# A change to a kernel

A Trainium2 kernel in Tile. Each change is traced through the code before it is run; then its result is given, and at the end why.

## The inputs

From the reference program:

~~~python
D_MODEL = 2048
BATCH = 1
SEQ = 512
DEPTH = 1
DEC_BATCH = 8
DEC_SEQ = 4
PAST_LEN = 2048
PAGE_SIZE = 128
HEAD_DIM = 64
D_CONV = D_MODEL // 2
N_HEADS = (D_MODEL // 2) // HEAD_DIM
D_ATTN = N_HEADS * HEAD_DIM
D_MIX = D_CONV + D_ATTN
CONV_A_WIDTH = 31
DIL_PATTERNS = ((128, 1), (512, 4), (2048, 16))
WIN_MAX = max(w for w, _ in DIL_PATTERNS)
ROPE_THETA = 10000.0
D_FF = 5632
FFN_CONV_WIDTH = 3
EPS = 1e-6
NEG_INF = -1e30
kernel_name = 'hymba_conformer_dilated_convffn_step'
_drawn_inputs = setup_inputs
def setup_inputs(seed: int = 0) -> dict:
    key = jax.random.key(seed)
    ks = jax.random.split(key, 26)
    def nrm(k, shape, s):
        return jax.random.normal(k, shape, jnp.float32) * s
    wb = min(WIN_MAX, PAST_LEN)
    L = DEPTH
    return {
        'x_prompt': nrm(ks[0], (BATCH, SEQ, D_MODEL), 1.0),
        'x_sample': nrm(ks[1], (DEC_BATCH, DEC_SEQ, D_MODEL), 1.0),
        'cache_win_k': nrm(ks[2], (L, DEC_BATCH, wb, N_HEADS, HEAD_DIM), 1.0),
        'cache_win_v': nrm(ks[3], (L, DEC_BATCH, wb, N_HEADS, HEAD_DIM), 1.0),
        'state_conv_a': nrm(ks[4], (L, DEC_BATCH, CONV_A_WIDTH - 1, D_CONV), 0.5),
        'state_ffn_conv': nrm(ks[5], (L, DEC_BATCH, FFN_CONV_WIDTH - 1, 2 * D_FF), 0.5),
        'c_prompt': nrm(ks[6], (BATCH, D_MODEL), 1.0),
        'c_sample': nrm(ks[7], (DEC_BATCH, D_MODEL), 1.0),
        'norm_mix_g': 1.0 + nrm(ks[8], (L, D_MODEL), 0.02),
        'norm_ffn_g': 1.0 + nrm(ks[9], (L, D_MODEL), 0.02),
        'w_ada': nrm(ks[10], (L, D_MODEL, 6 * D_MODEL), 0.5 * D_MODEL ** -0.5),
        'b_ada': nrm(ks[11], (L, 6 * D_MODEL), 0.02),
        'w_in': nrm(ks[12], (L, D_MODEL, 2 * D_CONV + 3 * D_ATTN), D_MODEL ** -0.5),
        'conv_a_w': nrm(ks[13], (L, CONV_A_WIDTH, D_CONV), CONV_A_WIDTH ** -0.5),
        'conv_a_b': nrm(ks[14], (L, D_CONV), 0.02),
        'ln_a_g': 1.0 + nrm(ks[15], (L, D_CONV), 0.02),
        'ln_a_b': nrm(ks[16], (L, D_CONV), 0.02),
        'q_norm_g': 1.0 + nrm(ks[17], (L, HEAD_DIM), 0.02),
        'k_norm_g': 1.0 + nrm(ks[18], (L, HEAD_DIM), 0.02),
        'w_out': nrm(ks[19], (L, D_MIX, D_MODEL), D_MIX ** -0.5),
        'w_up': nrm(ks[20], (L, D_MODEL, 2 * D_FF), D_MODEL ** -0.5),
        'ffn_conv_w': nrm(ks[21], (L, FFN_CONV_WIDTH, 2 * D_FF), FFN_CONV_WIDTH ** -0.5),
        'ffn_conv_b': nrm(ks[22], (L, 2 * D_FF), 0.02),
        'w_down': nrm(ks[23], (L, D_FF, D_MODEL), D_FF ** -0.5),
    }
def setup_inputs(seed=0):
    import zlib
    import numpy as np
    out = dict(_drawn_inputs(seed))
    spreads = {}
    factors = {'norm_mix_g': 2.77,
     'norm_ffn_g': 2.921,
     'conv_a_b': 8.0,
     'ln_a_g': 8.0,
     'ln_a_b': 8.0,
     'q_norm_g': 8.0,
     'k_norm_g': 2.839,
     'ffn_conv_b': 8.0}
    for name, (base, spread) in spreads.items():
        noise = np.random.default_rng([zlib.crc32(name.encode()), seed]).standard_normal(out[name].shape)
        drawn = base * np.exp(spread * noise) if base else spread * noise
        out[name] = __import__('jax').numpy.asarray(drawn.astype(out[name].dtype))
    for name, factor in factors.items():
        out[name] = (out[name] * factor).astype(out[name].dtype)
    return out
~~~

## The kernel

This version passes the check below. Parts that the changes do not touch are left out, as marked.

~~~python
from collections import deque
from contextlib import ExitStack
from functools import partial
from itertools import chain
import numpy as np
import concourse.bass as bass
import concourse.tile as tile
from concourse import mybir
F32 = mybir.dt.float32
F32R = mybir.dt.float32r
AF = mybir.ActivationFunctionType
ALU = mybir.AluOpType
AX = mybir.AxisListType
PSUM = bass.MemoryType.PSUM
P = 128
D = 2048
KT = D // P
SEQ = 512
DB = 8
DT = 4
HALF = 272
HP = 256
HS = 16
N_HEADS = 16
HD = 64
NP = N_HEADS // 2
DC = 1024
CT = DC // P
W_CONV = 31
D_FF = 5632
FT = D_FF // P
UT = 2 * FT
PAST = 2048
EPS = 1e-6
NEG = -1e30
PATTERNS = ((128, 1), (512, 4), (2048, 16))
NOLD = 896
NKEY = NOLD + DB * DT
USEG = 2 + SEQ
UW = USEG + DB * (2 + DT)
UN = UW - 2
CHUNK = 4
NCHUNK = FT // CHUNK
RAW_W = 3
RAW_S = 4
W_BUFS = 5
T_BUFS = 4
RATE = 2.3
FRATE = 4
TAPS = 4
SIDE2 = 4
PLAN = "a1 h2 a2 h3 a3 h4 a4 h5 a5 a6 a7 h6 m s q7 n v7"
RAW_G = 7
XN = 3
NFIRST = 8
FIRST = ((0, 1), (1, 1), (2, 2), (4, 4), (8, 4), (12, 4))
ADA_STAGES = ([(k, 16 + k, n) for k, n in FIRST] + [(32, 36, 4), (40, 44, 4)] +
              [(48 + k, 64 + k, 4) for k in (0, 4, 8, 12)] + [(80, 84, 4), (88, 92, 4)])
D2D = (PAST - DT) * DC // 8
OFF_IDENT, OFF_ONES, OFF_BLK = 0, 128, 256
OFF_HMASK = 384
C_SMALL = 392
C_ROPE = 2 * 2 * HALF
C_PM = 4 * P
C_SM = NKEY
def sample_positions():
    pos = np.arange(PAST)
    keep = (pos >= PAST - 512) | (pos % 16 < DT)
    return pos[keep]
def log_mult(delta):
    m = np.zeros(delta.shape, np.int64)
    for window, dil in PATTERNS:
        m += (delta >= 0) & (delta <= window) & (delta % dil == 0)
    return np.where(m > 0, 8.0 * np.log(np.maximum(m, 1)), NEG).astype(np.float32)
def token_positions():
    s = np.tile(PAST + np.arange(DT), DB // 2)
    return np.concatenate([np.arange(256), s, np.arange(256, 512), s])
def constants():
    small = np.zeros((P, C_SMALL), np.float32)
    small[:, OFF_IDENT:OFF_IDENT + P] = np.eye(P)
    small[:, OFF_ONES:OFF_ONES + P] = 1.0
    small[:, OFF_BLK:OFF_BLK + P] = np.kron(np.eye(2), np.ones((HD, HD)))
    rows = np.arange(P)
    small[:, OFF_HMASK:OFF_HMASK + 8] = ((rows // DT) % 8)[:, None] == np.arange(8)[None, :]
    half = HD // 2
    inv = np.float32(10000.0) ** (-np.arange(half, dtype=np.float32) / np.float32(half))
    ang = inv.astype(np.float32)[:, None] * token_positions().astype(np.float32)[None, :]
    cos, sin = np.cos(ang).astype(np.float32), np.sin(ang).astype(np.float32)
    rope = np.concatenate([np.tile(cos, (4, 1)), np.tile(np.concatenate([-sin, sin]), (2, 1))], axis=1)
    q = np.arange(P)
    pm = np.concatenate([log_mult(128 * (3 - b) + q[:, None] - q[None, :]) for b in range(4)], axis=1)
    t = rows % DT
    old = log_mult(PAST + t[:, None] - sample_positions()[None, :])
    b = rows // 16
    kb, kt = np.arange(DB * DT) // DT, np.arange(DB * DT) % DT
    new = np.where(b[:, None] == kb[None, :], log_mult(t[:, None] - kt[None, :]), np.float32(NEG))
    sm = np.concatenate([old, new], axis=1)
    return small, rope.astype(np.float32), pm.astype(np.float32), sm.astype(np.float32)
def build(ctx, tc, A):
    nc = tc.nc
    def pool(name, bufs=1, space=None, side=None, to=ctx):
        kw = {"name": name, "bufs": bufs}
        if space is not None:
            kw["space"] = space
        if side is not None:
            kw["side"] = side
        return to.enter_context(tc.tile_pool(**kw))
    pers = pool("pers")
    wp = pool("wp")
    hlp = pool("hlp")
    halfp = pool("halfp", bufs=2)
    ps_main = pool("ps_main", bufs=2, space=PSUM)
    def f32(p, shape, name, **kw):
        return p.tile(shape, F32, name=name, **kw)
    def main_ps():
        return ps_main.tile([P, 2, 512], F32, name="acc")
    def halves(t):
        return t[:, :, 0:HALF]
    def pv(t):
        return t[:, :, 0:HP]
    def sv(t):
        return t[:, :, HP:HALF]
    def sv4(t):
        return t[:, :, HP:HALF].rearrange("p c (b t) -> p c b t", t=DT)
    def strided(view, dims):
        return bass.AP(view.tensor, view.offset, [list(view.ap[0])] + dims)
    def per_batch(ap):
        return ap.rearrange("p (c b o) -> p c b o", c=2, o=1).broadcast_to([P, 2, DB // 2, DT])
# ... lines 129 to 131 left out
    nc.scalar.dma_start(small, A["c_small"])
    ident = small[:, OFF_IDENT:OFF_IDENT + P]
    ones = small[:, OFF_ONES:OFF_ONES + P]
    blk = small[:, OFF_BLK:OFF_BLK + P]
# ... lines 136 to 151 left out
    def raw_tile():
        return wp.tile([P, 1024], F32, name="raw_s", bufs=RAW_S)
    def load_w(src):
        raw = wp.tile([P, 1024], F32, name="raw_w", bufs=RAW_W)
        ins = nc.sync.dma_start(raw, src).ins
        return raw.rearrange("p (u a m) -> p u a m", u=2, m=P), ins
    def split_w(r3):
        hi = wp.tile([P, 4, P], F32R, name="whi", bufs=3)
        lo = wp.tile([P, 4, P], F32R, name="wlo", bufs=3)
        pace[0] = split(hi, lo, r3)
        return hi, lo
    def mm3(out, whi, wlo, xhi, xlo, start, stop):
        prods = ((whi, xhi), (whi, xlo), (wlo, xhi))
        for i, (w, x) in enumerate(prods):
            for c in range(2):
                nc.tensor.matmul(out[:, c, 0:HALF], lhsT=w, rhs=x[:, c, :],
                                 start=start and i == 0, stop=stop and i == 2)
    def mm_unit(out, src, xhi, xlo, k0, start, stop):
        raw, ins = load_w(src)
        for u in range(2):
            hi, lo = split_w(raw[:, u])
            tick(TAPS)
            for a in range(4):
                k = 4 * u + a
                mm3(out, hi[:, a, :], lo[:, a, :], xhi[:, k0 + k], xlo[:, k0 + k],
                    start and k == 0, stop and k == 7)
        return ins
    def mm_pair_unit(outs, src, xhi, xlo, k0, start, stop):
        raw, _ = load_w(src)
        for u in range(2):
            hi, lo = split_w(raw[:, u])
            for a in range(4):
                k = 2 * u + a // 2
                mm3(outs[a % 2], hi[:, a, :], lo[:, a, :], xhi[:, k0 + k], xlo[:, k0 + k],
                    start and k == 0, stop and k == 3)
    def run(*gens):
        for g in gens:
            for _ in g:
                pass
    background = deque()
    pend = [iter(())]
    heads = set()
    pace = [None]
    credit = [0.0]
    def tick(n):
        credit[0] = min(credit[0] + n, len(background))
        while credit[0] >= 1:
            credit[0] -= 1
            with tc.issue_after(pace[0]):
                background.popleft()()
    def interleave(main, side, rate):
        due = 0.0
        for n, _ in enumerate(main):
            if n % 2:
                next(pend[0], None)
            due += rate
            while due >= 1.0:
                due -= 1.0
                next(side, None)
    def ada_stage(psp, tmp, s, get=None):
        get = get or raw_tile
        t_a, t_b, n = ADA_STAGES[s]
        groups, w = min(4, 2 * n), P * max(1, n // 2)
        per = 1024 // (groups * w)
        ps = psp.tile([P, 512], F32, name="x", bufs=1)
        for i in range(KT // per):
            t = get()
            nc.sync.dma_start(t, A[f"w_ada{s}"][i])
            for k in range(per):
                kt = per * i + k
                for j in range(groups):
                    c = w * (groups * k + j)
                    nc.tensor.matmul(ps[32 * j:32 * j + 9, 0:w], lhsT=silc[:, kt, :], rhs=t[:, c:c + w],
                                     start=kt == 0, stop=kt == KT - 1)
            yield
        st = tmp.tile([P, 256], F32, name="ast", bufs=1)
        nc.gpsimd.memset(st[:, 0:w], 0.0)
        for j in range(groups):
            nc.scalar.copy(st[32 * j:32 * j + 9, 0:w], ps[32 * j:32 * j + 9, 0:w])
        pt = psp.tile([P, 512], F32, name="m")
        ns, nj = w // P, groups // 2
        for q in range(ns):
            nc.tensor.transpose(pt[:, q * P:(q + 1) * P], st[:, q * P:(q + 1) * P], ident)
        pt_v = pt[:, 0:w].rearrange("p (s j x) -> p j s x", s=ns, x=32)
        for u, t0 in enumerate((t_a, t_b)):
            nc.vector.tensor_tensor(
                modT[:, t0:t0 + n, :].rearrange("p (j s) r -> p j s r", j=nj),
                pt_v[:, nj * u:nj * u + nj, :, 0:9],
                b_ada[:, t0:t0 + n].rearrange("p (j s o) -> p j s o", j=nj, o=1).broadcast_to([P, nj, ns, 9]),
                op=ALU.add)
    def scale_fold(base, gains, k0, n):
        m = modT[:, base + k0:base + k0 + n, :]
        nc.vector.scalar_tensor_tensor(
            m, m, 1.0, gains[:, k0:k0 + n].rearrange("p (k o) -> p k o", o=1).broadcast_to([P, n, 9]),
            op0=ALU.add, op1=ALU.mult)
    def wtile(tmp):
        return tmp.tile([P, 2, HALF], F32, name="w", bufs=W_BUFS)
    def newton(dst, r, v, tmp, add, mul):
        a = wtile(tmp)
        nc.vector.scalar_tensor_tensor(a, v, add, r, op0=ALU.add, op1=ALU.mult)
        nc.vector.scalar_tensor_tensor(a, a, mul, r, op0=ALU.mult, op1=ALU.mult)
        nc.vector.scalar_tensor_tensor(dst, a, 1.5, r, op0=ALU.add, op1=ALU.mult)
    def rstd_from(ps, n, tmp, dst):
        r = wtile(tmp)
        nc.scalar.activation(r, halves(ps), AF.Ln, bias=eps_t[:, 0:1], scale=1.0 / n)
        nc.scalar.activation(r, r, AF.Exp, scale=-0.5)
        newton(dst, r, halves(ps), tmp, n * EPS, -0.5 / n)
    def sumsq(acc, src, tmp, first):
        if first:
            nc.scalar.activation(acc, src, AF.Square)
        else:
            sq = wtile(tmp)
            nc.scalar.activation(sq, src, AF.Square)
            nc.vector.tensor_tensor(acc, acc, sq, op=ALU.add)
    def ones_sum(ps, w, src, start=True, stop=True):
        for c in range(2):
            nc.tensor.matmul(ps[:, c, 0:HALF], lhsT=w, rhs=src[:, c, :], start=start, stop=stop)
    def modulated(xk, rstd, sc, sh, hi, lo, xn):
        nc.vector.tensor_tensor(xn, xk, rstd, op=ALU.mult)
        nc.scalar.activation(pv(xn), pv(xn), AF.Identity, bias=modT[:, sh, 0:1], scale=modT[:, sc, 0:1])
        nc.vector.tensor_tensor(sv4(xn), sv4(xn), per_batch(modT[:, sc, 1:9]), op=ALU.mult)
        nc.vector.tensor_tensor(sv4(xn), sv4(xn), per_batch(modT[:, sh, 1:9]), op=ALU.add)
        nc.scalar.copy(hi, xn)
        nc.vector.tensor_tensor(lo, xn, hi.bitcast(F32), op=ALU.subtract)
    def gated_add(dst, ps, gate, tmp):
        nc.vector.scalar_tensor_tensor(pv(dst), pv(ps), modT[:, gate, 0:1], pv(dst),
                                       op0=ALU.mult, op1=ALU.add)
        t = tmp.tile([P, 2, HS], F32, name="tg", bufs=2)
        nc.vector.tensor_tensor(t.rearrange("p c (b t) -> p c b t", t=DT), sv4(ps),
                                per_batch(modT[:, gate, 1:9]), op=ALU.mult)
        nc.vector.tensor_tensor(sv(dst), sv(dst), t, op=ALU.add)
    def split(hi, lo, src):
        nc.scalar.copy(hi, src)
        return nc.vector.tensor_tensor(lo, src, hi.bitcast(F32), op=ALU.subtract).ins
    def hl_tiles():
        return (hlp.tile([P, KT, 2, HALF], F32R, name="hhi"), hlp.tile([P, KT, 2, HALF], F32R, name="hlo"))
    def half_tile():
        return halfp.tile([P, 8, 2, HALF], F32, name="half")
    mid = ctx.enter_context(ExitStack())
    psm = pool("psm", bufs=3, space=PSUM, to=mid)
    with tc.issue_after(silu_ins):
        nc.scalar.preload_act_table_set("natural_log_exp_and_others")
    b1 = mid.enter_context(ExitStack())
    wk = pool("wk", bufs=4, to=b1)
    w_in = A["w_in"]
    rope = f32(wk, [P, 2, 2, HALF], "rope", bufs=1)
    pm = f32(wk, [P, C_PM], "pm", bufs=1)
    mixO = mixA = asum = None
    qs = f32(pers, [P, NP, 2, HS], "qs")
    kn = f32(pers, [P, NP, 2, HS], "kn")
    vn = f32(pers, [P, NP, 2, HS], "vn")
    r1 = mid.enter_context(ExitStack())
    part = f32(pool("partp", to=r1, side="right"), [P, NFIRST, 2, HALF], "part")
    def qkr_tile():
        return wk.tile([P, 2, HALF], F32, name="qkr", bufs=4)
    xh = [half_tile(), half_tile()]
    run(ada_stage(psm, wk, 0))
    for i in range(4):
        nc.sync.dma_start(xh[i // 2][:, 4 * (i % 2):4 * (i % 2) + 4], A["xT"][:, 4 * i:4 * i + 4])
    ssum = qkr_tile()
    for k in range(12):
        sumsq(ssum, xh[k // 8][:, k % 8], wk, k == 0)
    rstd1 = qkr_tile()
    ps = main_ps()
    ones_sum(ps, ones, ssum, True, False)
    for k in range(12, KT):
        sq = wtile(wk)
        ins = nc.scalar.activation(sq, xh[k // 8][:, k % 8], AF.Square).ins
        ones_sum(ps, ones, sq, False, k == KT - 1)
    rstd_from(ps, D, wk, rstd1)
    hhi, hlo = hl_tiles()
    with tc.issue_after(ins):
        nc.scalar.dma_start(rope, A["c_rope"])
        nc.scalar.dma_start(pm, A["c_pm"])
    def first_tile(t, blocks, k0, n):
        ps = main_ps()
        for a, (hi, lo) in enumerate(blocks):
            mm3(ps, hi, lo, xhi_k(k0 + a), xlo_k(k0 + a), a == 0, a == n - 1)
        if k0 == 0:
            nc.scalar.copy(part[:, t], halves(ps))
        else:
            nc.vector.tensor_tensor(part[:, t], halves(ps), part[:, t], op=ALU.add)
    def xhi_k(k):
        return hhi[:, k]
    def xlo_k(k):
        return hlo[:, k]
    def first_tiles(s, k0, n):
        for g in range(n):
            raw, _ = load_w(A[f"w_in0_{s}"][g])
            for u in range(2):
                hi, lo = split_w(raw[:, u])
                for j in range(4 // n):
                    first_tile((8 // n) * g + (4 // n) * u + j,
                               [(hi[:, n * j + a, :], lo[:, n * j + a, :]) for a in range(n)], k0, n)
                yield
    for s, (k0, n) in enumerate(FIRST):
        scale_fold(SC1, g_mix, k0, n)
        for k in range(k0, k0 + n):
            modulated(xh[k // 8][:, k % 8], rstd1, SC1 + k, SH1 + k, hhi[:, k], hlo[:, k], wtile(wk))
        if s + 1 < len(FIRST):
            ada = ada_stage(psm, wk, s + 1)
            interleave(first_tiles(s, k0, n), ada, FRATE)
            run(ada)
        else:
            run(first_tiles(s, k0, n))
    mixO = half_tile()
    def qk_tile(src, n, dst_new, hp):
        sq = wtile(wk)
        nc.scalar.activation(sq, src, AF.Square)
        qg = wtile(wk)
        for s in range(4):
            a, b = 32 * s, 32 * (s ^ 1)
            nc.scalar.copy(qg[a:a + 32], src[b:b + 32])
        r = wtile(wk)
        ss = []
        for c in range(2):
            s_ps = psm.tile([P, 512], F32, name="m")
            nc.tensor.matmul(s_ps[:, 0:HALF], lhsT=blk, rhs=sq[:, c, :], start=True, stop=True)
            nc.scalar.activation(r[:, c], s_ps[:, 0:HALF], AF.Ln, bias=eps_t[:, 0:1], scale=1.0 / HD)
            ss.append(s_ps)
        nc.scalar.activation(r, r, AF.Exp, scale=-0.5)
        for c in range(2):
            nc.vector.scalar_tensor_tensor(sq[:, c], ss[c][:, 0:HALF], HD * EPS, r[:, c], op0=ALU.add, op1=ALU.mult)
        out = qkr_tile()
        nc.vector.scalar_tensor_tensor(out, src, qkg[:, n:n + 1], rope[:, 0], op0=ALU.mult, op1=ALU.mult)
        nc.vector.scalar_tensor_tensor(qg, qg, qkg[:, 2 + n:3 + n], rope[:, 1], op0=ALU.mult, op1=ALU.mult)
        nc.vector.scalar_tensor_tensor(sq, sq, -0.5 / HD, r, op0=ALU.mult, op1=ALU.mult)
        nc.vector.scalar_tensor_tensor(r, sq, 1.5, r, op0=ALU.add, op1=ALU.mult)
        nc.vector.tensor_tensor(out, out, qg, op=ALU.add)
        nc.vector.tensor_tensor(out, out, r, op=ALU.mult)
        nc.gpsimd.tensor_copy(dst_new[:, hp], sv(out))
        return out
    def attn_prompt(hp, qr, kr, vt):
        for qi in range(4):
            n = P * (qi + 1)
            pts = []
            sps = []
            for par in range(2):
                rows = slice(HD * par, HD * par + HD)
                s_ps = psm.tile([P, 512], F32, name="m")
                sps.append(s_ps)
                lq = qr[rows, qi // 2, P * (qi % 2):P * (qi % 2) + P]
                if qi == 3:
                    nc.tensor.matmul(s_ps, lhsT=lq, rhs=kr[rows, :, 0:HP], start=True, stop=True)
                else:
                    n0 = min(n, HP)
                    nc.tensor.matmul(s_ps[:, 0:n0], lhsT=lq, rhs=kr[rows, 0, 0:n0], start=True, stop=True)
                    if qi == 2:
                        nc.tensor.matmul(s_ps[:, HP:n], lhsT=lq, rhs=kr[rows, 1, 0:P], start=True, stop=True)
            for par, s_ps in enumerate(sps):
                p = wk.tile([P, 512], F32, name="t2k", bufs=T_BUFS)
                st = wk.tile([P, 3], F32, name="st", bufs=8)
                nc.vector.tensor_tensor_reduce(p[:, 0:n], s_ps[:, 0:n], pm[:, 512 - n:512], scale=1.0,
                                               scalar=-3.0e38, op0=ALU.add, op1=ALU.max, accum_out=st[:, 0:1])
                nc.scalar.mul(st[:, 1:2], st[:, 0:1], -0.125)
                nc.scalar.activation(p[:, 0:n], p[:, 0:n], AF.Exp, bias=st[:, 1:2], scale=0.125, accum_out=st[:, 2:3])
                nc.scalar.activation(st[:, 0:1], st[:, 2:3], AF.Ln)
                nc.scalar.activation(st[:, 0:1], st[:, 0:1], AF.Exp, scale=-1.0)
                nc.scalar.mul(p[:, 0:n], p[:, 0:n], st[:, 0:1])
                t_ps = psm.tile([P, 512], F32, name="m")
                for kj in range(qi + 1):
                    nc.tensor.transpose(t_ps[:, P * kj:P * kj + P], p[:, P * kj:P * kj + P], ident)
                pt = wk.tile([P, 512], F32, name="t2k", bufs=T_BUFS)
                nc.scalar.copy(pt[:, 0:n], t_ps[:, 0:n])
                pts.append(pt)
            o_ps = psm.tile([P, 512], F32, name="m")
            for kj in range(qi + 1):
                for par in range(2):
                    rows = slice(HD * par, HD * par + HD)
                    nc.tensor.matmul(o_ps[rows, 0:P], lhsT=vt[:, kj, rows],
                                     rhs=pts[par][:, P * kj:P * kj + P], start=kj == 0, stop=kj == qi,
                                     skip_group_check=True)
            nc.scalar.copy(mixO[:, hp, qi // 2, P * (qi % 2):P * (qi % 2) + P], o_ps[:, 0:P])
            yield
    def project(t):
        if t < 6:
            if t < 5:
                return part[:, t]
            nc.scalar.copy(mixA[:, 5], part[:, t])
            return mixA[:, 5]
        ps = main_ps()
        mm_unit(ps, w_in[t, 0], hhi, hlo, 0, True, False)
        yield
        mm_unit(ps, w_in[t, 1], hhi, hlo, 8, False, True)
        src = wtile(wk)
        nc.scalar.copy(src, halves(ps))
        yield
        return src
    early = {}
    def qk_pair(hp):
        src = yield from project(3 * hp)
        qr = qk_tile(src, 0, qs, hp)
        src = yield from project(3 * hp + 1)
        kr = qk_tile(src, 1, kn, hp)
        nc.scalar.dma_start(A["o_k_p"][hp], pv(kr))
        early[hp] = qr, kr
    def v_part(hp):
        vT = yield from project(3 * hp + 2)
# ... lines 450 to 452 left out
        vt = wk.tile([P, 4, P], F32, name="vt", bufs=1)
        t_ps = psm.tile([P, 512], F32, name="m")
        for kj in range(4):
            nc.tensor.transpose(t_ps[:, P * kj:P * kj + P],
                                vT[:, kj // 2, P * (kj % 2):P * (kj % 2) + P], ident)
        nc.scalar.copy(vt.rearrange("p a b -> p (a b)"), t_ps)
        pend[0] = attn_prompt(hp, *early[hp], vt)
        heads.add(hp)
        yield
    def qkv(hp):
        return chain(qk_pair(hp), v_part(hp))
    def finish_attention():
        yield from pend[0]
    def ada_rest(stages, psp, tmp):
        for s in stages:
            yield from ada_stage(psp, tmp, s)
    def gate_tile(ps_g):
        sig = wtile(wk)
        sig_ins = nc.scalar.activation(sig, halves(ps_g), AF.Sigmoid).ins
        with tc.issue_after(sig_ins):
            nc.scalar.preload_act_table_set("natural_log_exp_and_others")
        return sig
    def conv_tile(i, ps_v, sig, g_p=None, g_s=None):
        if g_p is None:
            g_p = r2p.tile([P, 30 + SEQ], F32, name="g_p", bufs=2)
            g_s = r2p.tile([P, DB, 30 + DT], F32, name="g_s", bufs=2)
# ... lines 479 to 485 left out
        def win(j):
            return g_p[:, j:j + SEQ].rearrange("p (c n) -> p c n", c=2)
        def tap(j):
            nc.vector.scalar_tensor_tensor(pa, win(j), cw[:, i, j:j + 1], pa, op0=ALU.mult, op1=ALU.add)
        def sample(c):
            pr = wk.tile([P, 4, DT, W_CONV + 1], F32, name="t2k", bufs=T_BUFS)
            win_s = strided(g_s[:, 4 * c:4 * c + 4, :], [[30 + DT, 4], [1, DT], [1, W_CONV]])
            taps = cw[:, i, 0:W_CONV].rearrange("p (a o j) -> p a o j", a=1, o=1).broadcast_to([P, 4, DT, W_CONV])
            nc.vector.tensor_tensor(pr[:, :, :, 0:W_CONV], win_s, taps, op=ALU.mult)
            nc.vector.tensor_reduce(sv4(acc)[:, c], pr[:, :, :, 0:W_CONV], axis=AX.X, op=ALU.add)
            if c:
                nc.vector.tensor_scalar(sv(acc), sv(acc), cw[:, i, W_CONV:W_CONV + 1], None, op0=ALU.add)
                nc.scalar.dma_start(A["o_ca_s"][i], g_s)
        nc.scalar.activation(pa, win(0), AF.Identity, bias=cw[:, i, W_CONV:W_CONV + 1], scale=cw[:, i, 0:1])
# ... lines 500 to 502 left out
        if i:
            background.append(lambda: nc.gpsimd.tensor_tensor(asum, acc, asum if i > 1 else mixA[:, 0], op=ALU.add))
    def conv_group(i):
        sig = None
        for t in (1, 0):
            ps = main_ps()
            for h in range(2):
                mm_unit(ps, w_in[24 + 2 * i + t, h], hhi, hlo, 8 * h, h == 0, h == 1)
                if h and t:
                    sig = gate_tile(ps)
                elif h:
                    conv_tile(i, ps, sig)
                yield
    hk = NOLD // 2
    def attn_sample(j):
        while not {2 * j, 2 * j + 1} <= set(early):
            yield
        qb = r2p.tile([P, DB, 2, 32], F32, name="qb")
        nc.gpsimd.memset(qb, 0.0)
        for n in range(2):
            for par in range(2):
                rows = slice(HD * par, HD * par + HD)
                for o in range(2):
                    col = 16 * o + (2 * n + par) * DT
                    nc.gpsimd.tensor_copy(qb.rearrange("p (b o) n x -> p b o n x", o=2)[rows, :, o, n, col:col + DT],
                                          qs[rows, 2 * j + n].rearrange("p c (b o t) -> p (c b) o t", o=2, t=DT)[:, :, o])
        p = r2p.tile([P, NKEY], F32, name="p")
        st = wk.tile([P, 6], F32, name="sst", bufs=2)
        for h in range(2):
            w = hk + 32 * h
            s_ps = psm.tile([P, 512], F32, name="x", bufs=1)
            for o in range(2):
                for n in range(2):
                    ks = []
                    for u in range(2):
                        t = raw_tile()
                        nc.sync.dma_start(t[:, 0:2 * hk], A["kT_c"][j, h, o, n, u])
                        ks += [t[:, 0:hk], t[:, hk:2 * hk]]
                    for g in range(4):
                        nc.tensor.matmul(s_ps[32 * g:32 * g + 32, 0:hk], lhsT=qb[:, 2 * g + o, n, :],
                                         rhs=ks[g], start=o == 0 and n == 0, stop=o == 1 and n == 1,
                                         skip_group_check=True)
                    if h:
                        for g in range(4):
                            nc.tensor.matmul(s_ps[32 * g:32 * g + 32, hk:w], lhsT=qb[:, 2 * g + o, n, :],
                                             rhs=kn[:, 2 * j + n].rearrange("p c n -> p (c n)"),
                                             start=False, stop=o == 1 and n == 1, skip_group_check=True)
                yield
            nc.vector.tensor_tensor_reduce(p[:, h * hk:h * hk + w], s_ps[:, 0:w], smk[:, h * hk:h * hk + w], scale=1.0,
                                           scalar=st[:, 0:1] if h else -3.0e38, op0=ALU.add, op1=ALU.max,
                                           accum_out=st[:, 2 * h:2 * h + 1])
        nc.vector.tensor_scalar(st[:, 3:4], st[:, 2:3], -0.125, None, op0=ALU.mult)
        nc.scalar.activation(p, p, AF.Exp, bias=st[:, 3:4], scale=0.125, accum_out=st[:, 4:5])
        nc.vector.reciprocal(st[:, 5:6], st[:, 4:5])
        nc.vector.tensor_scalar(p, p, st[:, 5:6], None, op0=ALU.mult)
        yield
        o_ps = psm.tile([P, 512], F32, name="x", bufs=1)
        for kt in range(8):
            w = P if kt < 7 else 32
            if kt == 4:
                while not {2 * j, 2 * j + 1} <= heads:
                    yield
                vnew = r2p.tile([DB * DT, 1, 256], F32, name="vnew")
                t_ps = psm.tile([P, 512], F32, name="m")
                for n in range(2):
                    nc.tensor.transpose(t_ps[0:32, P * n:P * n + P], vn[:, 2 * j + n].rearrange("p c n -> p (c n)"), ident)
                nc.scalar.copy(vnew[:, 0], t_ps[0:32, 0:256])
            if kt % 4 == 0:
                t_ps = psm.tile([P, 512], F32, name="m")
                for q in range(4):
                    wq = P if kt + q < 7 else 32
                    nc.tensor.transpose(t_ps[0:wq, P * q:P * q + P], p[:, P * (kt + q):P * (kt + q) + wq], ident)
                pT = wk.tile([P, 512], F32, name="t2k", bufs=T_BUFS)
                if kt == 0:
                    nc.scalar.copy(pT, t_ps)
                else:
                    nc.scalar.copy(pT[:, 0:384], t_ps[:, 0:384])
                    nc.scalar.copy(pT[0:32, 384:512], t_ps[0:32, 384:512])
            rhs = []
            for u in range(2):
                if kt < 7:
                    t = raw_tile()
                    nc.sync.dma_start(t, A["v_c"][j, kt, u])
                    rhs += [t[:, 0:512], t[:, 512:1024]]
                else:
                    rhs += [vnew.broadcast_to([DB * DT, 2, 256])] * 2
            for g in range(4):
                c0 = P * (kt % 4) + 32 * g
                nc.tensor.matmul(o_ps[32 * g:32 * g + 32, :], lhsT=pT[0:w, c0:c0 + 32], rhs=rhs[g],
                                 start=kt == 0, stop=kt == 7)
            yield
        om = wk.tile([P, 8, HD], F32, name="t2k", bufs=T_BUFS)
        nc.vector.tensor_tensor(om, o_ps.rearrange("p (h d) -> p h d", d=HD),
                                hmask.rearrange("p (h o) -> p h o", o=1).broadcast_to([P, 8, HD]), op=ALU.mult)
        od = wk.tile([P, HD], F32, name="t2k", bufs=T_BUFS)
        nc.vector.tensor_reduce(od, om.rearrange("p h d -> p d h"), axis=AX.X, op=ALU.add)
        t_ps = psm.tile([P, 512], F32, name="m")
        nc.tensor.transpose(t_ps[0:HD, 0:P], od, ident)
        src = t_ps[0:HD, 0:P].rearrange("p (c b n r t) -> p c b n r t", c=2, n=2, r=2, t=DT)
        for n in range(2):
            for par in range(2):
                nc.scalar.copy(sv4(mixO[HD * par:HD * par + HD, 2 * j + n]), src[:, :, :, n, par, :])
        yield
    mixA = half_tile()
    run(qkv(0))
    conv_tile(0, part[:, 7], gate_tile(part[:, 6]), mixA[:, 7].rearrange("p c n -> p (c n)")[:, 0:30 + SEQ],
              mixA[:, 6, 0].rearrange("p (b w) -> p b w", b=DB))
    run(qkv(1))
    r1.close()
    r2 = mid.enter_context(ExitStack())
    r2p = pool("r2", to=r2, side="right")
    smk = f32(r2p, [P, C_SM], "smk")
    asum = f32(r2p, [P, 2, HALF], "asum")
    nc.scalar.dma_start(smk, A["c_sm"])
    side = chain(ada_rest(range(6, 8), psm, wk), attn_sample(0), ada_rest(range(8, 10), psm, wk), attn_sample(1),
                 ada_rest(range(10, 12), psm, wk), attn_sample(2), ada_rest(range(12, 13), psm, wk), attn_sample(3))
    ln = {}
    def ln_mean():
        tick(len(background))
        ps = main_ps()
        ones_sum(ps, ones, asum)
        ln["mean"] = wtile(wk)
        nc.scalar.activation(ln["mean"], halves(ps), AF.Copy, scale=-1.0 / DC)
        yield
    def ln_var():
        ps = main_ps()
        for i in range(CT):
            nc.vector.tensor_tensor(mixA[:, i], mixA[:, i], ln["mean"], op=ALU.add)
            sq = wtile(wk)
            nc.scalar.activation(sq, mixA[:, i], AF.Square)
            ones_sum(ps, ones, sq, start=i == 0, stop=i == CT - 1)
        ln["rstd"] = wtile(wk)
        rstd_from(ps, DC, wk, ln["rstd"])
        yield
    def ln_apply():
        for i in range(CT):
            nc.vector.tensor_tensor(mixA[:, i], mixA[:, i], ln["rstd"], op=ALU.mult)
            ins = nc.scalar.activation(mixA[:, i], mixA[:, i], AF.Silu, bias=cw[:, i, W_CONV + 2:W_CONV + 3],
                                       scale=cw[:, i, W_CONV + 1:W_CONV + 2]).ins
        with tc.issue_after(ins):
            nc.scalar.preload_act_table_set("natural_log_exp_and_others")
        yield
    layer_norm = {"m": ln_mean, "s": ln_var, "n": ln_apply}
    steps = {"a": conv_group, "h": qkv, "q": qk_pair, "v": v_part}
    interleave(chain.from_iterable(steps[k[0]](int(k[1])) if len(k) > 1 else layer_norm[k]() for k in PLAN.split()), side, RATE)
    mhi, mlo = hl_tiles()
    for i in range(CT):
# ... lines 650 to 652 left out
    def gated(m, ps, tmp):
        gated_add(x2[m // 8][:, m % 8], ps, G1 + m, tmp)
    def first_pair(h, tmp):
        pss = [main_ps(), main_ps()]
        for q in range(2):
            mm_pair_unit(pss, A["w_out0"][2 * h + q], mhi, mlo, 8 * h + 4 * q, q == 0, q == 1)
            yield
        for j in range(2):
            gated(j, pss[j], tmp)
    def conv_half():
        yield from first_pair(0, wk)
        for m in range(2, 8):
            ps = main_ps()
            mm_unit(ps, A["w_out"][m, 0], mhi, mlo, 0, True, True)
            gated(m, ps, wk)
            yield
# ... lines 669 to 674 left out
    for i in range(CT):
        split(mhi[:, 8 + i], mlo[:, 8 + i], mixO[:, i])
    r2.close()
    b1.close()
    o1 = mid.enter_context(ExitStack())
    op = pool("op", bufs=4, to=o1)
    x2.append(half_tile())
    nc.scalar.dma_start(x2[1], A["xT"][:, 8:16])
    ssum2 = op.tile([P, 2, HALF], F32, name="ssum", bufs=1)
    def rest():
        yield from first_pair(1, op)
        for m in range(2):
            sumsq(ssum2, x2[0][:, m], op, m == 0)
        for m in range(2, KT):
            ps = main_ps()
            for h in range(1 if m < 8 else 0, 2):
                mm_unit(ps, A["w_out"][m, h], mhi, mlo, 8 * h, h == 0 or m < 8, h == 1)
                yield
            gated(m, ps, op)
            sumsq(ssum2, x2[m // 8][:, m % 8], op, False)
    def raw_g():
        return op.tile([P, 1024], F32, name="raw_g", bufs=RAW_G)
    run(rest())
    rstd2 = op.tile([P, 2, HALF], F32, name="rstd", bufs=1)
    ps = main_ps()
# ... lines 700 to 702 left out
    for k in range(KT):
        xn = op.tile([P, 2, HALF], F32, name="xn", bufs=XN)
        modulated(x2[k // 8][:, k % 8], rstd2, SC2 + k, SH2 + k, h2hi[:, k], h2lo[:, k], xn)
    run(ada_stage(psm, op, 13, get=raw_g))
    mid.close()
    fs = ctx.enter_context(ExitStack())
    psf = pool("psf", bufs=2, space=PSUM, to=fs)
    fp = pool("fp", bufs=1, to=fs)
    fw = f32(fp, [P, UT, 4], "fw")
    nc.scalar.dma_start(fw, A["ffn_conv"])
    copies = [(n, b, i) for n in "kv" for b in range(DB) for i in range(8)]
    turn = [0]
    def ffn_ps():
        turn[0] += 1
        if turn[0] % 2:
            return main_ps()
        return psf.tile([P, 2, 512], F32, name="acc2")
    def shift_cache(ins, n=1):
        for _ in range(n):
            if copies:
                name, b, i = copies.pop(0)
                with tc.issue_after(ins):
                    nc.sync.dma_start(
                        A[f"o_{name}_s"][b, i * D2D:(i + 1) * D2D].rearrange("(p f) -> p f", p=P),
                        A[f"cache_{name}"][b, DT * DC + i * D2D:DT * DC + (i + 1) * D2D].rearrange("(p f) -> p f", p=P))
    def up_conv(m, st_in, tails, slot, ps=None):
        if ps is None:
            ps = ffn_ps()
            for h in range(2):
# ... lines 732 to 734 left out
        us = fp.tile([P, UW], F32, name="us", bufs=2)
        seg = us[:, USEG:].rearrange("p (b w) -> p b w", w=2 + DT)
        nc.gpsimd.memset(us[:, 0:2], 0.0)
        nc.gpsimd.tensor_copy(seg[:, :, 0:2], st_in[:, slot])
        nc.scalar.copy(us[:, 2:USEG].rearrange("p (c n) -> p c n", c=2), pv(ps))
        nc.scalar.copy(us[:, USEG:].rearrange("p (c b w) -> p c b w", c=2, w=2 + DT)[:, :, :, 2:], sv4(ps))
        nc.gpsimd.tensor_copy(tails[:, slot, 0, :], us[:, SEQ:SEQ + 2])
        nc.gpsimd.tensor_copy(tails[:, slot, 1:9, :], seg[:, :, DT:DT + 2])
        acc = fp.tile([P, UN], F32, name="ca", bufs=2)
# ... lines 744 to 748 left out
    def up_pair(f, st_in, tails, j):
        pss = (None, None)
        if f == 0:
            pss = (ffn_ps(), ffn_ps())
# ... lines 753 to 757 left out
        a = fp.tile([P, 2, HALF], F32, name="a", bufs=1)
        nc.vector.tensor_tensor(pv(a), gt[:, 0:SEQ].rearrange("p (c n) -> p c n", c=2),
                                vl[:, 0:SEQ].rearrange("p (c n) -> p c n", c=2), op=ALU.mult)
        def smp(t):
            return strided(t[:, USEG:UN], [[24, 2], [6, 4], [1, DT]])
        nc.vector.tensor_tensor(sv4(a), smp(gt), smp(vl), op=ALU.mult)
        hi = fp.tile([P, 2, HALF], F32R, name="ahi", bufs=6)
        lo = fp.tile([P, 2, HALF], F32R, name="alo", bufs=6)
# ... lines 766 to 783 left out
    for c in range(NCHUNK):
        st_in = fp.tile([P, 2 * CHUNK, DB, 2], F32, name="st_in", bufs=2)
        nc.scalar.dma_start(st_in, A["state_f"][c])
        tails = fp.tile([P, 2 * CHUNK, 9, 2], F32, name="tails", bufs=2)
# ... lines 788 to 791 left out
        nc.scalar.dma_start(A["o_fc"][c], tails)
    down(NCHUNK - 1, True)
    assert not copies
def tok(xp, xs):
    s = xs.reshape(DB * DT, -1)
    return np.concatenate([xp[0:256], s[0:16], xp[256:512], s[16:32]], axis=0)
def untok(y):
    p = np.concatenate([y[0:256], y[272:528]], axis=0)
    s = np.concatenate([y[256:272], y[528:544]], axis=0)
    return p, s
def chan(a, n):
    return np.asarray(a).reshape(n, P).T
def kernel(**inputs):
    import concourse.bacc as _bacc
    from concourse.bass_utils import run_bass_kernel_spmd as _run
    I = {k: np.asarray(v) for k, v in inputs.items()}
    small, rope, pm, sm = constants()
    def units(w, tiles):
        a = w.reshape(2, 8, P, -1, P)
        a = a.transpose(3, 0, 2, 1, 4)
        return np.ascontiguousarray(a[tiles].reshape(len(tiles), 2, P, 8 * P))
    xT = np.ascontiguousarray(tok(I["x_prompt"][0], I["x_sample"]).T.reshape(KT, P, 2, HALF).transpose(1, 0, 2, 3))
    c9 = np.concatenate([I["c_prompt"], I["c_sample"]], axis=0)
    cT = np.ascontiguousarray(c9.T.reshape(KT, P, 9).transpose(1, 0, 2))
# ... lines 816 to 821 left out
    qk_g = np.stack([np.tile(np.roll(g, s), 2) for s in (0, HD // 2) for g in (I["q_norm_g"][0], I["k_norm_g"][0])],
                    axis=1)
    def pair_units(w, pairs):
        a = w.reshape(4, 4, P, -1, P)[:, :, :, pairs]
        return np.ascontiguousarray(a.transpose(3, 0, 2, 1, 4, 5).reshape(len(pairs), 4, P, 8 * P))
    a_tiles = [t for i in range(CT) for t in (i, CT + i)]
    qkv_tiles = [16 + 8 * n + hp for hp in range(NP) for n in range(3)]
    w_in = units(I["w_in"][0], np.array(qkv_tiles + a_tiles))
    w4 = I["w_in"][0].reshape(KT, P, -1, P)[:, :, np.array(qkv_tiles[:6] + [CT, 0])].transpose(1, 2, 0, 3)
    w_in0 = {f"w_in0_{i}": w4[:, :, k:k + n].reshape(P, n, 1024).transpose(1, 0, 2) for i, (k, n) in enumerate(FIRST)}
    w_out0 = pair_units(I["w_out"][0], np.array([[0, 1]]))[0]
    w_up0 = pair_units(I["w_up"][0], np.array([[0, FT]]))[0]
    wa = I["w_ada"][0].reshape(KT, P, 96, P)
    w_ada = {}
    for i, (t_a, t_b, n) in enumerate(ADA_STAGES):
        per = 4 // n
        a = np.concatenate([wa[:, :, t:t + n] for t in (t_a, t_b)], axis=2).reshape(KT // per, per, P, 2 * n * P)
# ... lines 839 to 855 left out
    arrays = {
        "c_small": small, "c_rope": rope.reshape(P, 2, 2, HALF), "c_pm": pm, "c_sm": sm,
        "xT": xT, "cT": cT, "params": params, "conv_a": conv_a, "ffn_conv": ffn_conv, "qk_g": qk_g,
        **w_ada, **w_in0, "w_in": w_in, "w_out0": w_out0, "w_up0": w_up0, "w_out": w_out, "w_up": w_up, "w_down": w_down,
# ... lines 860 to 863 left out
    outs = {
        "o_y": (KT, P, 2, HALF), "o_k_p": (NP, P, 2, HP), "o_v_p": (NP, P, 2, HP),
        "o_k_n": (P, NP, 2, HS), "o_v_n": (P, NP, 2, HS),
        "o_ca_p": (CT, P, 30), "o_ca_s": (CT, P, DB, 30 + DT),
        "o_fc": (NCHUNK, P, 2 * CHUNK, 9, 2),
# ... lines 869 to 871 left out
    aps = {k: nc.dram_tensor(k, a.shape, mybir.dt.from_np(a.dtype), kind="ExternalInput").ap()
           for k, a in arrays.items()}
    for k, s in outs.items():
        aps[k] = nc.dram_tensor(k, s, F32, kind="ExternalOutput").ap()
    with tile.TileContext(nc, schedule_with_timeline_sim=True) as tc, ExitStack() as ctx:
        build(ctx, tc, aps)
    r = _run(nc, [arrays], core_ids=[0]).results[0]
    R = {k: np.asarray(r[k]) for k in outs}
    yp, ys = untok(R["o_y"].reshape(D, 2 * HALF).T)
    def heads(a):
        return np.ascontiguousarray(a.reshape(DC, SEQ).T.reshape(1, 1, SEQ, N_HEADS, HD))
    def new_rows(a):
        return a.reshape(2, HD, NP, DB, DT).transpose(3, 4, 2, 0, 1).reshape(DB, DT, N_HEADS, HD)
    def window(old, new):
        return np.concatenate([old.reshape(DB, PAST - DT, N_HEADS, HD), new_rows(new)], axis=1)[None]
    fc = R["o_fc"].reshape(NCHUNK, P, CHUNK, 2, 9, 2).transpose(4, 5, 3, 0, 2, 1).reshape(9, 2, 2 * D_FF)
    return (
        np.ascontiguousarray(yp)[None], np.ascontiguousarray(ys).reshape(DB, DT, D),
        heads(R["o_k_p"]), heads(R["o_v_p"]),
        np.ascontiguousarray(R["o_ca_p"].reshape(DC, 30).T)[None, None],
        np.ascontiguousarray(fc[0])[None, None],
        window(R["o_k_s"], R["o_k_n"]), window(R["o_v_s"], R["o_v_n"]),
        np.ascontiguousarray(R["o_ca_s"].reshape(DC, DB, 30 + DT)[:, :, DT:].transpose(1, 2, 0))[None],
        np.ascontiguousarray(fc[1:9])[None],
    )
~~~

## The check

Each version is built for the chip and then run in the instruction-level simulator with its race detector on. The run must end, and the outputs must be finite and agree with the reference within bounds. A version can fail by a data race, a semaphore race, a deadlock, NaN or inf, wrong values, a read of memory that it has not written, or a refusal by the build. The simulator fills memory that was never written with NaN and refuses most reads of bytes that still belong to an earlier tile. Tile gives a tile its slot at its first write; tiles of one tag take their slots in the order in which the code first writes them, while other ready work may be reordered; a deadlock over slots is found when the kernel is built.

## Change 1, to the kernel above

~~~diff
--- before.py
+++ after.py
@@ -45,6 +45,8 @@
 RAW_S = 4
 W_BUFS = 5
 T_BUFS = 4
+QKR = 4
+XB = 1
 RATE = 2.3
 FRATE = 4
 TAPS = 4
@@ -213,7 +215,7 @@
         t_a, t_b, n = ADA_STAGES[s]
         groups, w = min(4, 2 * n), P * max(1, n // 2)
         per = 1024 // (groups * w)
-        ps = psp.tile([P, 512], F32, name="x", bufs=1)
+        ps = psp.tile([P, 512], F32, name="x", bufs=XB)
         for i in range(KT // per):
             t = get()
             nc.sync.dma_start(t, A[f"w_ada{s}"][i])
@@ -227,7 +229,8 @@
         st = tmp.tile([P, 256], F32, name="ast", bufs=1)
         nc.gpsimd.memset(st[:, 0:w], 0.0)
         for j in range(groups):
-            nc.scalar.copy(st[32 * j:32 * j + 9, 0:w], ps[32 * j:32 * j + 9, 0:w])
+            copy = nc.scalar.copy if j % 2 else nc.vector.tensor_copy
+            copy(st[32 * j:32 * j + 9, 0:w], ps[32 * j:32 * j + 9, 0:w])
         pt = psp.tile([P, 512], F32, name="m")
         ns, nj = w // P, groups // 2
         for q in range(ns):
@@ -288,7 +291,7 @@
     def half_tile():
         return halfp.tile([P, 8, 2, HALF], F32, name="half")
     mid = ctx.enter_context(ExitStack())
-    psm = pool("psm", bufs=3, space=PSUM, to=mid)
+    psm = pool("psm", bufs=4 - XB, space=PSUM, to=mid)
     with tc.issue_after(silu_ins):
         nc.scalar.preload_act_table_set("natural_log_exp_and_others")
     b1 = mid.enter_context(ExitStack())
@@ -303,7 +306,7 @@
     r1 = mid.enter_context(ExitStack())
     part = f32(pool("partp", to=r1, side="right"), [P, NFIRST, 2, HALF], "part")
     def qkr_tile():
-        return wk.tile([P, 2, HALF], F32, name="qkr", bufs=4)
+        return wk.tile([P, 2, HALF], F32, name="qkr", bufs=QKR)
     xh = [half_tile(), half_tile()]
     run(ada_stage(psm, wk, 0))
     for i in range(4):
@@ -382,24 +385,33 @@
         nc.gpsimd.tensor_copy(dst_new[:, hp], sv(out))
         return out
     def attn_prompt(hp, qr, kr, vt):
+        rows = [slice(HD * par, HD * par + HD) for par in range(2)]
         for qi in range(4):
             n = P * (qi + 1)
-            pts = []
-            sps = []
-            for par in range(2):
-                rows = slice(HD * par, HD * par + HD)
-                s_ps = psm.tile([P, 512], F32, name="m")
-                sps.append(s_ps)
-                lq = qr[rows, qi // 2, P * (qi % 2):P * (qi % 2) + P]
+            shared = qi < 2
+            def pair(alloc):
+                if shared:
+                    t = alloc()
+                    return [t[:, 256 * par:256 * par + 256] for par in range(2)]
+                return [alloc(), alloc()]
+            def m_tile():
+                return psm.tile([P, 512], F32, name="m")
+            def t_tile():
+                return wk.tile([P, 512], F32, name="t2k", bufs=T_BUFS)
+            sps = pair(m_tile)
+            for par, s_ps in enumerate(sps):
+                lq = qr[rows[par], qi // 2, P * (qi % 2):P * (qi % 2) + P]
                 if qi == 3:
-                    nc.tensor.matmul(s_ps, lhsT=lq, rhs=kr[rows, :, 0:HP], start=True, stop=True)
+                    nc.tensor.matmul(s_ps, lhsT=lq, rhs=kr[rows[par], :, 0:HP], start=True, stop=True)
                 else:
                     n0 = min(n, HP)
-                    nc.tensor.matmul(s_ps[:, 0:n0], lhsT=lq, rhs=kr[rows, 0, 0:n0], start=True, stop=True)
+                    nc.tensor.matmul(s_ps[:, 0:n0], lhsT=lq, rhs=kr[rows[par], 0, 0:n0], start=True, stop=True)
                     if qi == 2:
-                        nc.tensor.matmul(s_ps[:, HP:n], lhsT=lq, rhs=kr[rows, 1, 0:P], start=True, stop=True)
+                        nc.tensor.matmul(s_ps[:, HP:n], lhsT=lq, rhs=kr[rows[par], 1, 0:P], start=True, stop=True)
+            ps = pair(t_tile) if shared else [None, None]
+            tps = pts = None
             for par, s_ps in enumerate(sps):
-                p = wk.tile([P, 512], F32, name="t2k", bufs=T_BUFS)
+                p = ps[par] if shared else t_tile()
                 st = wk.tile([P, 3], F32, name="st", bufs=8)
                 nc.vector.tensor_tensor_reduce(p[:, 0:n], s_ps[:, 0:n], pm[:, 512 - n:512], scale=1.0,
                                                scalar=-3.0e38, op0=ALU.add, op1=ALU.max, accum_out=st[:, 0:1])
@@ -408,17 +420,27 @@
                 nc.scalar.activation(st[:, 0:1], st[:, 2:3], AF.Ln)
                 nc.scalar.activation(st[:, 0:1], st[:, 0:1], AF.Exp, scale=-1.0)
                 nc.scalar.mul(p[:, 0:n], p[:, 0:n], st[:, 0:1])
-                t_ps = psm.tile([P, 512], F32, name="m")
-                for kj in range(qi + 1):
-                    nc.tensor.transpose(t_ps[:, P * kj:P * kj + P], p[:, P * kj:P * kj + P], ident)
-                pt = wk.tile([P, 512], F32, name="t2k", bufs=T_BUFS)
-                nc.scalar.copy(pt[:, 0:n], t_ps[:, 0:n])
-                pts.append(pt)
-            o_ps = psm.tile([P, 512], F32, name="m")
+                if not shared:
+                    t_ps = m_tile()
+                    for kj in range(qi + 1):
+                        nc.tensor.transpose(t_ps[:, P * kj:P * kj + P], p[:, P * kj:P * kj + P], ident)
+                    pt = t_tile()
+                    nc.scalar.copy(pt[:, 0:n], t_ps[:, 0:n])
+                    pts = (pts or []) + [pt]
+            if shared:
+                t_ps = m_tile()
+                for par in range(2):
+                    for kj in range(qi + 1):
+                        c = 256 * par + P * kj
+                        nc.tensor.transpose(t_ps[:, c:c + P], ps[par][:, P * kj:P * kj + P], ident)
+                pt = t_tile()
+                nc.scalar.copy(pt.rearrange("p (a b) -> p a b", a=2)[:, :, 0:n],
+                               t_ps.rearrange("p (a b) -> p a b", a=2)[:, :, 0:n])
+                pts = [pt[:, 256 * par:256 * par + 256] for par in range(2)]
+            o_ps = m_tile()
             for kj in range(qi + 1):
                 for par in range(2):
-                    rows = slice(HD * par, HD * par + HD)
-                    nc.tensor.matmul(o_ps[rows, 0:P], lhsT=vt[:, kj, rows],
+                    nc.tensor.matmul(o_ps[rows[par], 0:P], lhsT=vt[:, kj, rows[par]],
                                      rhs=pts[par][:, P * kj:P * kj + P], start=kj == 0, stop=kj == qi,
                                      skip_group_check=True)
             nc.scalar.copy(mixO[:, hp, qi // 2, P * (qi % 2):P * (qi % 2) + P], o_ps[:, 0:P])
@@ -530,7 +552,7 @@
         st = wk.tile([P, 6], F32, name="sst", bufs=2)
         for h in range(2):
             w = hk + 32 * h
-            s_ps = psm.tile([P, 512], F32, name="x", bufs=1)
+            s_ps = psm.tile([P, 512], F32, name="x", bufs=XB)
             for o in range(2):
                 for n in range(2):
                     ks = []
@@ -556,7 +578,7 @@
         nc.vector.reciprocal(st[:, 5:6], st[:, 4:5])
         nc.vector.tensor_scalar(p, p, st[:, 5:6], None, op0=ALU.mult)
         yield
-        o_ps = psm.tile([P, 512], F32, name="x", bufs=1)
+        o_ps = psm.tile([P, 512], F32, name="x", bufs=XB)
         for kt in range(8):
             w = P if kt < 7 else 32
             if kt == 4:
@@ -612,7 +634,7 @@
     r2 = mid.enter_context(ExitStack())
     r2p = pool("r2", to=r2, side="right")
     smk = f32(r2p, [P, C_SM], "smk")
-    asum = f32(r2p, [P, 2, HALF], "asum")
+    asum = mixO[:, NP - 1]
     nc.scalar.dma_start(smk, A["c_sm"])
     side = chain(ada_rest(range(6, 8), psm, wk), attn_sample(0), ada_rest(range(8, 10), psm, wk), attn_sample(1),
                  ada_rest(range(10, 12), psm, wk), attn_sample(2), ada_rest(range(12, 13), psm, wk), attn_sample(3))
~~~

### Trace

1. The hunks, in order.
- `QKR = 4`, `XB = 1`: new constants.
- `ada_stage`: tag "x" takes `bufs=XB`; the copies `ps` to `st` go to VectorE for even j and ScalarE for odd j.
- `psm` takes `bufs=4 - XB`; tag "qkr" takes `bufs=QKR`.
- `attn_prompt`: for qi 0 and 1 both heads share one "m" bank for scores, one "t2k" tile for `p`, one "m" bank for transposes and one "t2k" tile for `pt`. For qi 2 and 3 each head keeps its own tiles.
- `attn_sample`: two "x" tiles take `bufs=XB`.
- `asum` becomes the view `mixO[:, 7]` in place of its own tile in `r2p`.

2. Constants. 4 − 1 = 3, XB = 1 and QKR = 4 equal the old literals. PSUM holds `acc` 2 × 2 banks, "m" 3 and "x" 1, which is 8 banks as before. SBUF shrinks by `asum`, 2 × 272 × 4 = 2176 bytes.

3. `ada_stage` copies. Stage 0 has n = 1, groups = 2, w = 128. j = 0 is VectorE on partitions 0:9 and j = 1 is ScalarE on 32:41. Stage 3 has n = 4, groups = 4, w = 256, so VectorE takes 0:9 and 64:73 and ScalarE takes 32:41 and 96:105. Do the two engines collide in bank "x"? The Trainium skill, "PSUM — Partial Sum Buffer", places collisions at bank × quadrant, and the slices `32 * j:32 * j + 9` give each copy its own quadrant. An fp32 VectorE read of PSUM is legal. The matmuls wrote exactly `[32j:32j+9, 0:w]`, and the writes to `st` follow the memset as tracked overlaps.

4. Shared score bank, qi = 0, n = 128, n0 = 128. `pair(m_tile)` allocates one tile, and `sps` is columns 0:256 and 256:512 of it.
- par 0: `lhsT=lq` is `qr[0:64, 0, 0:128]`, `rhs` is `kr[0:64, 0, 0:128]`, the output is all 128 partitions, columns 0:128.
- par 1: `lhsT` is `qr[64:128, 0, 0:128]`, `rhs` is `kr[64:128, 0, 0:128]`, the output is all 128 partitions, columns 256:384 of the same bank.

For qi = 1, n0 = 256, and the outputs are columns 0:256 and 256:512. Both matmuls carry `start=True`. Does the second destroy the first result? It clears written-bits and leaves data, and nothing accumulates on these columns afterwards, so the values stand if the writes are ordered.

5. Are those two writes kept apart? K is 64 in each. The Trainium skill, "TensorE: Matmul & The Clock Gate", takes the row tile from the operands' start partition and states that matmuls in distinct row groups run concurrently, a few nanoseconds apart, although they start and end in program order. Par 0 is row tile 0 and par 1 is row tile 64. The loop `for par, s_ps in enumerate(sps)` issues them back to back on TensorE, both inputs `qr` and `kr` are complete, and the bytes are disjoint. Tile gives two TensorE instructions in one bank queue order only, which does not separate row tiles. The PSUM page states that different row tiles of one tiling mode writing one bank × quadrant raise a collision at four or more columns. Here both write all four quadrants with 128 columns. In the old code `psm.tile(...)` sat inside the `par` loop, and that separate bank per row tile is what the change removes. No printed line puts a wait between the two, so this is a PSUM bank conflict at qi = 0 and qi = 1 of every head.

6. Rest of the shared path. `p = ps[par]` is written on `[0:n]` of each 256-column half by `tensor_tensor_reduce` before any read. For qi = 0 the transposes land at c = 0 and 256, and for qi = 1 at c = 0, 128, 256 and 384. Each reads 128 partitions, so all use the full row range. The copy `rearrange("p (a b) -> p a b", a=2)[:, :, 0:n]` reads 0:128 and 256:384 for qi = 0 and all 512 columns for qi = 1, exactly the written columns. `pts[par][:, P * kj:P * kj + P]` stays within 256. The `o_ps` matmuls write partitions 0:64 and 64:128, which are different quadrants with K = 128.

7. Slots. The shared path takes three "m" tiles (scores, `t_ps`, `o_ps`) against 3 slots and two "t2k" tiles against 4. For qi = 3 the order is s0, s1, t0, t1, o. t1 needs s0 released, which follows its reduce, and o needs s1 released, likewise. This sequence is unchanged and forms no cycle.

8. `asum` on `mixO[:, 7]`. The writer is the queued `nc.gpsimd.tensor_tensor(asum, acc, asum if i > 1 else mixA[:, 0])`. At i = 1 it reads `mixA[:, 0]` and writes `asum`, so the first read at i = 2 finds written bytes. The last reader is `ones_sum(ps, ones, asum)` in `ln_mean`, after `tick(len(background))` drains the queue. The binding of `acc` in `conv_tile` is left out. GpSimd on SBUF is legal. `mixO` already holds its slot, since `attn_prompt` of head 0 writes it from the first steps of a1.

9. Do the true writers of `mixO[:, 7]` come after that read?
- Prompt columns: `attn_prompt(7, ...)` is set in `v7`, and PLAN orders "m s q7 n v7", so it follows `m`.
- Sample columns: `attn_sample(3)` writes `mixO[..., 2 * j + n]` = 6 and 7. It spins in `while not {6, 7} <= set(early)` until `q7` ends and again at kt = 4 until 7 is in `heads`, both after `m`.

The prompt copies cover `[0:2, 0:256]` and the sample copies cover `[256:272]` on both partition halves, so no sum survives into `split(mhi[:, 8 + i], ...)`. The lines that drain `pend[0]` and `side` before that split are left out. Tile orders these overwrites after the read in `ones_sum`, and the alias holds.

10. Weighing. Steps 2, 3 and 6 to 9 close on printed lines. Step 5 does not close: two row tiles write the same bank and quadrants with nothing between them. The structure is the same on every schedule and is first met at head 0, qi = 0, on the first advance of `pend[0]`. The forecast is a PSUM bank conflict, reported as a data race. A builder that rejects the pair, or a detector that accepts queue order, are the less likely outcomes.

Verdict before the run: it fails with a data race (chance of passing: 22 in 100).

### Result

The version failed with a data race.

~~~text
PsumBankConflict: PSUM bank conflict (core 0): PE WRITE(m_1952) and the earlier PE WRITE(m_1952) both use PSUM bank 6, partitions 0-31, and nothing orders them: the earlier instruction is PE instruction #1216 and engine PE is only synchronized with PE instructions through #1178. PSUM collision: two Tensor Engine matmuls from different row tiles (stationary operands at SBUF partitions 0 and 64, tiling mode 64x128) write the same PSUM bank quadrant (partitions 0-127 and 0-127) without ordering. The PE array runs different row tiles of one tiling mode concurrently; on trn2 this is NRT error 1004 (PSUM_COLLISION) at 4 or more fp32 columns per matmul and silently wrong sums at 1-2 columns.
Prior Instruction I-1953 :  PE Matmult wait:S[DVE_49]>=210 out=[dt.float32@m_1952_set:[[512, 128], [1, 128]]] in=[dt.float32@qkr_1871_set:[[544, 64], [1, 128]], dt.float32@qkr_1846_set:[[544, 64], [1, 128]]] start_tensor_calc=True stop_tensor_calc=True tile_size=(64, 128) tile_position=(0, 0) 
Current Instruction I-1954 :  PE Matmult out=[dt.float32@m_1952_set+256:[[512, 128], [1, 128]]] in=[dt.float32@qkr_1871_set+34816:[[544, 64], [1, 128]], dt.float32@qkr_1846_set+34816:[[544, 64], [1, 128]]] start_tensor_calc=True stop_tensor_calc=True tile_size=(64, 128) tile_position=(64, 0)  update:S[PE_49]+=2
~~~

## Trying a fix

Step 5 found this fault: I-1953 and I-1954 are its par 0 and par 1 matmuls, positions (0, 0) and (64, 0), both into `m_1952`, bank 6. `sps = pair(m_tile)` set it off; each row tile needs its own bank. No other printed sharing mixes row tiles.

~~~diff
--- before.py
+++ after.py
@@ -399,5 +399,5 @@
             def t_tile():
                 return wk.tile([P, 512], F32, name="t2k", bufs=T_BUFS)
-            sps = pair(m_tile)
+            sps = [m_tile(), m_tile()]
             for par, s_ps in enumerate(sps):
                 lq = qr[rows[par], qi // 2, P * (qi % 2):P * (qi % 2) + P]
~~~

Two score tiles alive together lie in different banks, as before change 1. The shared transposes read all 128 partitions, so one bank is safe there. For qi 0 and 1 the "m" order becomes s0, s1, t, o over 3 slots; o waits only for the reduce that frees s0, so no cycle forms. PSUM totals stay at 8 banks. The remaining risk is a fault in the `asum` alias that the first failure hid behind left-out lines. Chance of passing: 88 in 100.

The patched version passed the check.

The run confirms that with `sps = [m_tile(), m_tile()]` the check passes, and that `asum` on `mixO[:, NP - 1]` causes no fault there; it was not run on a chip. The patch cures the fault and gives up only the shared score bank at qi 0 and 1. "each row tile needs its own bank" is too strict: a wait between the two writes would also separate them. No other hunk was tested alone, and the printed code shows no other place to mend.

## Why change 1 failed

The deciding rule is in the Trainium skill, "PSUM — Partial Sum Buffer": different row tiles may not write one bank × quadrant at the same time, disjoint columns included, and software must keep them apart. Before the change `psm.tile(...)` inside the `par` loop protected these lines, since two live tiles never share a bank. A chip would be harmed too: that page gives error 1004 at four or more fp32 columns per matmul, and these write 128 or 256.

The trace in hindsight. Step 5 decided it, and the run of the failing version bears it out. One detail of step 8 is false: `run(qkv(1))` sets `pend[0]` to `attn_prompt(1, ...)` before the steps of PLAN begin, so in a1 it is head 1 and not head 0 that `interleave` advances. The step's conclusion about `asum` does not depend on which head writes `mixO` first. Steps 8 and 9 rested partly on left-out lines, the binding of `acc` and the draining of `pend[0]` and `side`. The patched version keeps `asum = mixO[:, NP - 1]`, the split `ada_stage` copies and the shared transposes, and it passed at `RATE = 2.3`, so the conclusions of steps 3, 6, 8 and 9 hold in the simulator. Step 7 counted three "m" tiles for the shared path; the patched version takes four over the same 3 slots, and no deadlock was found. Step 10's doubts are settled: the build accepted the pair and the detector refused queue order. Which head failed is likely head 0; the message does not name it.

To carry over. When a change packs the outputs of several matmuls into one PSUM tile, compare the start partitions of their operands: K = 64 matmuls from partitions 0 and 64 are different row tiles and, in one tiling mode, need separate banks, a wait or an explicit drain if they write the same quadrants. Disjoint columns and TensorE queue order do not separate them.
